# A change to a kernel

A Trainium2 kernel in Tile for eight cores. Each change is traced through the code before it is run; then its result is given, and at the end why.

## The inputs

From the reference program:

~~~python
D_MODEL = 2048
BATCH = 1
SEQ = 256
DEPTH = 1
MEM_TOKENS = 256
HEAD_DIM = 64
N_Q_HEADS = 16
N_KV_HEADS = 4
Q_PER_KV = N_Q_HEADS // N_KV_HEADS
ATTN_WIDTH = N_Q_HEADS * HEAD_DIM
KV_WIDTH = N_KV_HEADS * HEAD_DIM
WINDOW = 128
BLOCK = 128
ROPE_THETA = 10000.0
CONV_WIDTH = 1024
CONV_K = 3
X_HEADS = 4
X_HEAD_DIM = 128
X_WIDTH = X_HEADS * X_HEAD_DIM
FFN_HIDDEN = -(-(8 * D_MODEL) // (3 * 256)) * 256
EPS = 1e-6
IN_SIZES = (ATTN_WIDTH, KV_WIDTH, KV_WIDTH, CONV_WIDTH, CONV_WIDTH, CONV_WIDTH, D_MODEL, D_MODEL)
IN_WIDTH = ATTN_WIDTH + 2 * KV_WIDTH + 3 * CONV_WIDTH + 2 * D_MODEL
kernel_name = "hybrid_gated_swa_shortconv_xattn_block"
_drawn_inputs = setup_float32
def setup_float32(seed: int = 0) -> dict:
    key = jax.random.key(0)
    ks = jax.random.split(key, 20)
    f32 = jnp.float32
    def w(k, shape, fan_in):
        return jax.random.normal(k, shape, f32) * (fan_in ** -0.5)
    def gain(k, shape):
        return 1.0 + 0.01 * jax.random.normal(k, shape, f32)
    return {
        "x": jax.random.normal(ks[0], (BATCH, SEQ, D_MODEL), f32),
        "mem": jax.random.normal(ks[1], (BATCH, MEM_TOKENS, D_MODEL), f32),
        "g_mix": gain(ks[2], (DEPTH, D_MODEL)),
        "w_in": w(ks[3], (DEPTH, D_MODEL, IN_WIDTH), D_MODEL),
        "conv_w": w(ks[4], (DEPTH, CONV_K, CONV_WIDTH), CONV_K),
        "attn_sinks": 0.5 * jax.random.normal(ks[5], (DEPTH, N_Q_HEADS), f32),
        "w_attn_proj": w(ks[6], (DEPTH, ATTN_WIDTH, D_MODEL), ATTN_WIDTH),
        "w_conv_proj": w(ks[7], (DEPTH, CONV_WIDTH, D_MODEL), CONV_WIDTH),
        "w_mix_out": w(ks[8], (DEPTH, D_MODEL, D_MODEL), D_MODEL),
        "g_xattn": gain(ks[9], (DEPTH, D_MODEL)),
        "g_mem": gain(ks[10], (DEPTH, D_MODEL)),
        "w_xq": w(ks[11], (DEPTH, D_MODEL, X_WIDTH), D_MODEL),
        "w_xkv": w(ks[12], (DEPTH, D_MODEL, 2 * X_WIDTH), D_MODEL),
        "w_xo": w(ks[13], (DEPTH, X_WIDTH, D_MODEL), X_WIDTH),
        "g_ffn": gain(ks[14], (DEPTH, D_MODEL)),
        "w_ffn_in": w(ks[15], (DEPTH, D_MODEL, 2 * FFN_HIDDEN), D_MODEL),
        "w_ffn_out": w(ks[16], (DEPTH, FFN_HIDDEN, D_MODEL), FFN_HIDDEN),
        "g_final": gain(ks[17], (D_MODEL,)),
    }
def setup_float32(seed=0):
    import zlib
    import numpy as np
    out = dict(_drawn_inputs(seed))
    spreads = {}
    factors = {'g_mix': 5.835,
     'attn_sinks': 200.0,
     'g_xattn': 64.0,
     'g_mem': 64.0,
     'g_ffn': 200.0,
     'g_final': 179.84}
    for name, (base, spread) in spreads.items():
        noise = np.random.default_rng([zlib.crc32(name.encode()), seed]).standard_normal(out[name].shape)
        drawn = base * np.exp(spread * noise) if base else spread * noise
        out[name] = __import__('jax').numpy.asarray(drawn.astype(out[name].dtype))
    for name, factor in factors.items():
        out[name] = (out[name] * factor).astype(out[name].dtype)
    return out
def setup_inputs():
    return {k: jnp.asarray(v).astype(jnp.bfloat16) for k, v in setup_float32(0).items()}
~~~

## The kernel

This version passes the check below.

~~~python
import numpy as np
from concourse import mybir
import concourse.bass as bass
BF = mybir.dt.bfloat16
F32 = mybir.dt.float32
FH = mybir.dt.float16
FR = mybir.dt.float32r
ACT = mybir.ActivationFunctionType
OP = mybir.AluOpType
AX = mybir.AxisListType
G8 = [list(range(8))]
ALL = ("core_a", "core_b", "hbm")
EPS = 1e-6
def input_shard_spec():
    return {
        "attn_sinks": (None, ALL),
        "conv_w": (None, None, ALL),
        "w_attn_proj": (None, None, ALL),
        "w_conv_proj": (None, None, ALL),
        "w_mix_out": (None, None, ALL),
        "w_xq": (None, ALL, None),
        "w_xkv": (None, None, ALL),
        "w_xo": (None, None, ALL),
        "w_ffn_out": (None, ALL, None),
    }
def _consts():
    inv = 10000.0 ** (-np.arange(32, dtype=np.float64) / 32)
    ang = np.arange(256, dtype=np.float64)[None, :] * inv[:, None]
    cos, sin = np.cos(ang), np.sin(ang)
    c = np.concatenate([cos, cos, cos, cos], 0)
    s = np.concatenate([-sin, sin, -sin, sin], 0)
    pq = np.zeros((128, 128))
    dk = np.zeros((128, 128))
    pk = np.zeros((128, 128))
    for d in range(128):
        pq[d + 32 if d % 64 < 32 else d - 32, d] = 1.0
        e = d % 64
        dk[e, d] = 1.0
        pk[e + 32 if e < 32 else e - 32, d] = 1.0
    k = np.arange(128)
    own = np.where(k[None, :] > k[:, None], 1.0, 0.0)
    prev = np.where(k[None, :] <= k[:, None], 1.0, 0.0)
    return np.eye(128).astype(np.float32), np.concatenate([c, s, pq, dk, pk, prev, own], 1).astype(np.float16)
def kernel(tc, ins, outs):
    nc = tc.nc
    out = outs[0]
    pe, dve, act, pool, sp = nc.tensor, nc.vector, nc.scalar, nc.gpsimd, nc.sync
    pid = sp.partition_id()
    eye_np, const_np = _consts()
    eye_d = nc.inline_tensor(eye_np, name="eye_c")
    const_d = nc.inline_tensor(const_np, name="const_c")
    def dep(after, before):
        tc.add_manual_dep(
            after.ins, before.ins.name,
            mybir.DependencyInfo(mybir.DependencyClass.Sync, mybir.DependencyReason.DATA), reason="")
    with tc.sbuf_pool(name="big", bufs=1) as big, tc.sbuf_pool(name="sm", bufs=1) as sm, \
            tc.psum_pool(name="ps", bufs=8) as pp, \
            tc.manual_schedule(engines={mybir.EngineType.SP, mybir.EngineType.PE,
                                        mybir.EngineType.Activation, mybir.EngineType.DVE}):
        KB = 1024
        def bt(shape, dt, name, off):
            return big.tile(shape, dt, name=name, offset=int(off * KB))
        def st(shape, dt, name, bufs=1, tag=None):
            return sm.tile(shape, dt, name=name, tag=tag or name, bufs=bufs)
        cur = {"ea": 120.0, "eb": 108.0, "ec": 164.0, "rx": 168.0, "ffn": 60.0, "wg": 104.0, "lt": 156.0}
        size = {F32: 4, FR: 4, BF: 2, FH: 2}
        def rt(region, shape, dt, name):
            n = size[dt]
            for d in shape[1:]:
                n *= d
            o = cur[region]
            cur[region] = o + -(-n // 32) * 32 / KB
            return bt(shape, dt, name, o)
        def bank(shape, dt, name):
            return pp.tile(shape, dt, name=name, tag="bank")
        def tmp(name):
            return st([128, 256], F32, name, bufs=6, tag="tmp")
        def tt(eng, o, a, b, op):
            return eng.tensor_tensor(o, a, b, op=op)
        act.preload_act_table_set("natural_log_exp_and_others")
        eye32 = st([128, 128], F32, "eye32")
        pm = st([16, 128], BF, "pm")
        prm = st([67, 128], BF, "prm")
        xn = bt([128, 2, 2048], BF, "xn", 0)
        x_v = ins["x"][0].rearrange("(h p) c -> p h c", p=128)
        def vec(n):
            return (ins[n] if n == "g_final" else ins[n][0]).rearrange("(k p) -> k p", p=128)
        sp.dma_start(out=eye32[:], in_=eye_d[:, :])
        act.dma_start(out=pm[:], in_=vec("g_mix"))
        for c in range(4):
            sp.dma_start(out=xn[:, :, 512 * c:512 * c + 512], in_=x_v[:, :, 512 * c:512 * c + 512])
        w_in = ins["w_in"][0].rearrange("(k p) c -> p k c", p=128)
        wcv = [bt([128, 16, 128], BF, f"wcv{i}", 40 + 4 * i) for i in range(3)]
        wq = bt([128, 16, 128], BF, "wq", 52)
        wkv = bt([128, 16, 128], BF, "wkv", 56)
        wg = bt([128, 2, 16, 256], BF, "wg", 60)
        cst = rt("ea", [128, 1152], FH, "cst")
        sinkb = st([128, 2], BF, "sinkb")
        def ld_conv(i):
            sp.dma_start(out=wcv[i][:], in_=w_in[:, :, bass.ds(pid * 128 + 1536 + 1024 * i, 128)])
        ld_conv(0)
        sp.dma_start(out=wkv[:, :, 0:64], in_=w_in[:, :, bass.ds((pid // 2) * 64 + 1024, 64)])
        sp.dma_start(out=wkv[:, :, 64:128], in_=w_in[:, :, bass.ds((pid // 2) * 64 + 1280, 64)])
        sp.dma_start(out=wq[:], in_=w_in[:, :, bass.ds(pid * 128, 128)])
        sp.dma_start(out=cst[:], in_=const_d[:, :])
        for i, n in enumerate(["g_mem", "g_xattn", "g_ffn", "g_final"]):
            sp.dma_start(out=prm[16 * i:16 * i + 16, :], in_=vec(n))
        sp.dma_start(out=prm[64:67, :], in_=ins["conv_w"][0])
        sp.dma_start(out=sinkb[:], in_=ins["attn_sinks"][0].partition_broadcast(128))
        ld_conv(1)
        ld_conv(2)
        def ld_gate(i):
            for k in range(2):
                sp.dma_start(out=wg[:, i, 8 * k:8 * k + 8, :], in_=w_in[:, 8 * k:8 * k + 8, bass.ds(pid * 256 + 4608 + 2048 * i, 256)])
        ld_gate(0)
        ld_gate(1)
        memn = bt([128, 2, 2048], BF, "memn", 0)
        m_v = ins["mem"][0].rearrange("(h p) c -> p h c", p=128)
        for c in range(2):
            sp.dma_start(out=memn[:, :, 1024 * c:1024 * c + 1024], in_=m_v[:, :, 1024 * c:1024 * c + 1024])
        xon = st([128, 2, 256], BF, "xon")
        sp.dma_start(out=xon[:], in_=x_v[:, :, bass.ds(pid * 256, 256)])
        wcp = bt([128, 8, 256], BF, "wcp", 112)
        wap = bt([128, 8, 256], BF, "wap", 116)
        wxkv = bt([128, 16, 128], BF, "wxkv", 108)
        wmix = bt([128, 16, 256], BF, "wmix", 120)
        mix_v = ins["w_mix_out"][0].rearrange("(k p) c -> p k c", p=128)
        wxq = bt([128, 2, 512], BF, "wxq", 164)
        wxo = bt([128, 4, 256], BF, "wxo", 166)
        w1t = [bt([128, 2, 1408], BF, f"w1t{i}", (40 + 5.5 * i) if i < 3 else (76 + 5.5 * (i - 3))) for i in range(8)]
        w2t = [bt([128, 2048], BF, f"w2t{i}", 4 * i) for i in range(6)]
        f_v = ins["w_ffn_in"][0].rearrange("(k p) (a c) -> p k a c", p=128, a=2)
        def ld(dst, srcv, gate=None):
            d = sp.dma_start(out=dst, in_=srcv)
            if gate is not None:
                dep(d, gate)
        def ld_ffn_in(i, gate=None):
            for a, dst, off, n in ((0, 0, 0, 704), (1, 768, 0, 640), (1, 704, 640, 64)):
                ld(w1t[i][:, :, dst:dst + n], f_v[:, 2 * i:2 * i + 2, a, bass.ds(pid * 704 + off, n)], gate if dst == 0 else None)
        cva = bt([128, 8, 2, 256], BF, "cva", 128)
        ata = bt([128, 8, 256], BF, "ata", 136)
        msa = bt([128, 2, 2, 8, 2, 128], BF, "msa", 140)
        eqr = [rt("rx", [128, 8, 80], F32, f"eqr{h}") for h in range(2)]
        oxa = [rt("rx", [128, 8, 64], BF, f"oxa{h}") for h in range(2)]
        kva = bt([128, 8, 2, 256], BF, "kva", 156)
        u3a = [rt("rx", [128, 8, 258], BF, f"u3a{h}") for h in range(2)]
        ccm = tc.collective(replica_groups=G8, shared_outs=[msa[:], kva[:], cva[:], ata[:]] + [t[:] for t in eqr + oxa + u3a], sems=13)
        cc = ccm.__enter__()
        AG = dict(repeat="R p f -> S p R f")
        A2A = dict(rearrange="R p (S f) -> S p R f", sizes={"S": 8})
        nsem = [0]
        def send(dst, srcv, acq, **kw):
            i = nsem[0]
            nsem[0] += 1
            inc = cc.remote_dma_broadcast_einops(dst, srcv, remote_sem=cc.sems[i], **kw)
            cc.wait_inc(cc.sems[i], inc, acquire=[acq])
        eyeb = st([128, 128], BF, "eyeb")
        eyeh = st([128, 128], FH, "eyeh")
        ones32 = st([128, 128], F32, "ones32")
        epst = st([128, 1], F32, "epst")
        dve.memset(ones32[:], 1.0)
        dve.memset(epst[:], EPS)
        dve.tensor_copy(eyeb[:], eye32[:])
        dve.tensor_copy(eyeh[:], eye32[:])
        pm_ps = bank([128, 16], BF, "pm_ps")
        pe.transpose(pm_ps[:], pm[:], eyeb[0:16, 0:16])
        g_mix = st([128, 16], F32, "g_mix")
        dve.tensor_copy(g_mix[:], pm_ps[:])
        def load_T8(nat, q, g, hi, lo, nm):
            tps = [bank([128, 4, 2, 128], BF, f"{nm}tp{q}{i}") for i in range(2)]
            for k in range(8):
                for h in range(2):
                    kk = 8 * q + k
                    pe.transpose(tps[k % 2][:, k // 2, h, :], nat[:, h, kk * 128:kk * 128 + 128], eyeb[:])
            for k in range(8):
                kk = 8 * q + k
                srcv = tps[k % 2][:, k // 2, :, :].rearrange("p h f -> p (h f)")
                act.activation(hi[:, kk, :], srcv, ACT.Copy, scale=g[:, kk:kk + 1])
                dve.scalar_tensor_tensor(lo[:, kk, :], srcv, g[:, kk:kk + 1], hi[:, kk, :], op0=OP.mult, op1=OP.subtract)
        def rsq(dst, srcv, nm):
            ln = st(list(dst.shape), F32, f"{nm}lnv")
            act.activation(ln[:], srcv, ACT.Ln, scale=1.0 / 2048, bias=epst[:])
            act.activation(dst, ln[:], ACT.Exp, scale=-0.5)
        def diag(r, n, nm):
            dg = tmp(f"{nm}dg")
            for h in range(n):
                dve.tensor_scalar(dg[:, 128 * h:128 * h + 128], eye32[:], r[:, h:h + 1], None, op0=OP.mult)
            return dg
        def row_bcast(dg, n, nm):
            rp = bank([128, 128 * n], F32, f"{nm}rp")
            pe.matmul(rp[:], ones32[:], dg[:, 0:128 * n], start=True, stop=True)
            R = st([128, 128 * n], F32, f"{nm}R")
            act.copy(R[:], rp[:])
            return R
        def sumsq(nat, nm):
            ss = st([128, 2], F32, f"{nm}ss")
            for h in range(2):
                act.activation(nat[:, h, :], nat[:, h, :], ACT.Square, accum_out=ss[:, h:h + 1])
            r = st([128, 2], F32, f"{nm}r")
            rsq(r[:], ss[:], nm)
            return r
        def acc(p, w, u, n0, n):
            for k in range(16):
                mm = pe.matmul(p, w(k), u[:, k, :], start=(n0 + k == 0), stop=(n0 + k == n - 1))
            return mm
        def sigmoid_(t, shape_sl):
            act.activation(t, t, ACT.Exp, scale=-1.0)
            act.activation(t, t, ACT.Ln, bias=1.0)
            act.activation(shape_sl, t, ACT.Exp, scale=-1.0)
        uh = bt([128, 16, 256], FH, "uh", 8)
        ul = bt([128, 16, 256], FH, "ul", 16)
        ur = bt([128, 16, 256], FR, "ur", 24)
        for q in range(2):
            load_T8(xn, q, g_mix, uh, ul, "x")
            for i in range(2):
                ks = slice(8 * q + 4 * i, 8 * q + 4 * i + 4)
                tt(pool, ur[:, ks, :], uh[:, ks, :], ul[:, ks, :], OP.add)
        r1 = sumsq(xn, "x")
        mask = st([128, 256], BF, "mask")
        dve.tensor_scalar(mask[:], cst[:, 896:1152], -1e30, None, op0=OP.mult)
        dg1 = diag(r1, 2, "x")
        z_ps = bank([128, 256], F32, "z_ps")
        acc(z_ps[:], lambda k: wcv[0][:, k, :], uh, 0, 32)
        acc(z_ps[:], lambda k: wcv[0][:, k, :], ul, 16, 32)
        kv_ps = bank([128, 256], F32, "kv_ps")
        acc(kv_ps[:], lambda k: wkv[:, k, :], uh, 0, 16)
        q_ps = bank([128, 256], F32, "q_ps")
        acc(q_ps[:], lambda k: wq[:, k, :], uh, 0, 16)
        R = row_bcast(dg1, 2, "x")
        qraw, kraw = rt("eb", [128, 256], FH, "qraw"), rt("eb", [64, 256], FH, "kraw")
        act.copy(kraw[:], kv_ps[0:64, :])
        act.activation(qraw[:], q_ps[:], ACT.Copy, scale=0.125)
        gb_ps = bank([128, 256], F32, "gb_ps")
        acc(gb_ps[:], lambda k: wcv[1][:, k, :], uh, 0, 32)
        prm_ps = bank([128, 67], BF, "prm_ps")
        pe.transpose(prm_ps[:], prm[:], eyeb[0:67, 0:67])
        kd = bank([128, 2, 256], F32, "kd")
        Pq, Dk, Pk = cst[:, 512:640], cst[:, 640:768], cst[:, 768:896]
        pe.matmul(kd[:, 0, :], Dk[0:64, :], kraw[:], start=True, stop=True)
        pe.matmul(kd[:, 1, :], Pk[0:64, :], kraw[:], start=True, stop=True)
        qrot = bank([128, 256], F32, "qrot")
        pe.matmul(qrot[:], Pq, qraw[:], start=True, stop=True)
        cosR, sinR = rt("ea", [128, 256], F32, "cosR"), rt("ea", [128, 256], F32, "sinR")
        tt(dve, cosR[:], cst[:, 0:256], R[:], OP.mult)
        tt(dve, sinR[:], cst[:, 256:512], R[:], OP.mult)
        vT = rt("eb", [128, 256], BF, "vT")
        tt(dve, vT[64:128, :], kv_ps[64:128, :], R[64:128, :], OP.mult)
        qT, kT = rt("eb", [128, 256], FH, "qT"), rt("eb", [128, 256], FH, "kT")
        t1, t2, t3, t4 = tmp("t1"), tmp("t2"), tmp("t3"), tmp("t4")
        tt(dve, t3[:], kd[:, 0, :], cosR[:], OP.mult)
        tt(dve, t4[:], kd[:, 1, :], sinR[:], OP.mult)
        tt(dve, kT[:], t3[:], t4[:], OP.add)
        tt(dve, t1[:], qraw[:], cosR[:], OP.mult)
        tt(dve, t2[:], qrot[:], sinR[:], OP.mult)
        tt(dve, qT[:], t1[:], t2[:], OP.add)
        zr = rt("ea", [128, 256], F32, "zr")
        tt(dve, zr[:], z_ps[:], R[:], OP.mult)
        prmT = st([128, 67], F32, "prmT")
        act.copy(prmT[:], prm_ps[:])
        g_mem, cw = prmT[:, 0:16], prmT[:, 64:67]
        sk4 = st([128, 2, 2], F32, "sk4")
        act.copy(sk4[:], sinkb[:].unsqueeze(2).broadcast_to([128, 2, 2]))
        sk = sk4[:].rearrange("p a b -> p (a b)")
        acc(gb_ps[:], lambda k: wcv[1][:, k, :], ul, 16, 32)
        vtp = bank([128, 2, 64], BF, "vtp")
        for b in range(2):
            pe.transpose(vtp[:, b, :], vT[64:128, 128 * b:128 * b + 128], eyeb[64:128, 64:128])
        v2 = rt("eb", [128, 2, 2, 64], BF, "v2")
        for b in range(2):
            act.copy(v2[:, :, b, :], vtp[:])
        gc_ps = bank([128, 256], F32, "gc_ps")
        acc(gc_ps[:], lambda k: wcv[2][:, k, :], uh, 0, 32)
        gbr = rt("ea", [128, 256], F32, "gbr")
        tt(dve, gbr[:], gb_ps[:], R[:], OP.mult)
        mx = st([128, 4], F32, "mx")
        S = []
        for h in range(2):
            s = bank([128, 384], F32, f"S{h}")
            S.append(s)
            hs = slice(64 * h, 64 * h + 64)
            pe.matmul(s[:, 0:128], qT[hs, 0:128], kT[hs, 0:128], start=True, stop=False)
            pe.matmul(s[:, 0:128], eyeb[:], mask[:, 128:256], start=False, stop=True)
            pe.matmul(s[:, 128:384], qT[hs, 128:256], kT[hs, :], start=True, stop=False)
            pe.matmul(s[:, 128:384], eyeb[:], mask[:], start=False, stop=True)
            dve.tensor_reduce(mx[:, 2 * h:2 * h + 1], s[:, 0:128], axis=AX.X, op=OP.max)
            dve.tensor_reduce(mx[:, 2 * h + 1:2 * h + 2], s[:, 128:384], axis=AX.X, op=OP.max)
        m4, nm4, dse, es4, sum4, rd4 = [st([128, 4], F32, f"sm{i}") for i in range(6)]
        tt(dve, m4[:], mx[:], sk, OP.max)
        dve.tensor_scalar(nm4[:], m4[:], -1.0, None, op0=OP.mult)
        tt(dve, dse[:], sk, m4[:], OP.subtract)
        acc(gc_ps[:], lambda k: wcv[2][:, k, :], ul, 16, 32)
        P = [rt("ec", [128, 384], FH, f"P{h}") for h in range(2)]
        act.activation(es4[:], dse[:], ACT.Exp)
        for h in range(2):
            for b in range(2):
                sl = slice(0, 128) if b == 0 else slice(128, 384)
                i = 2 * h + b
                act.activation(P[h][:, sl], S[h][:, sl], ACT.Exp, bias=nm4[:, i:i + 1], accum_out=sum4[:, i:i + 1])
        wgr = bt([128, 2, 16, 256], FR, "wgr", 76)
        for k in range(2):
            pool.tensor_copy(wgr[:, 0, 8 * k:8 * k + 8, :], wg[:, 0, 8 * k:8 * k + 8, :])
        for k in range(2):
            pool.tensor_copy(wgr[:, 1, 8 * k:8 * k + 8, :], wg[:, 1, 8 * k:8 * k + 8, :])
        tt(dve, rd4[:], sum4[:], es4[:], OP.add)
        dve.reciprocal(rd4[:], rd4[:])
        PN = [rt("ec", [128, 384], FH, f"PN{h}") for h in range(2)]
        for h in range(2):
            for b in range(2):
                sl = slice(0, 128) if b == 0 else slice(128, 384)
                dve.tensor_scalar(PN[h][:, sl], P[h][:, sl], rd4[:, 2 * h + b:2 * h + b + 1], None, op0=OP.mult)
        cz = rt("ea", [128, 258], F32, "cz")
        pool.memset(cz[:, 0:2], 0.0)
        gcr, y0, y1 = tmp("gcr"), tmp("y0"), tmp("y1")
        tt(dve, gcr[:], gc_ps[:], R[:], OP.mult)
        tt(dve, cz[:, 2:258], zr[:], gcr[:], OP.mult)
        dve.tensor_scalar(y0[:], cz[:, 0:256], cw[:, 0:1], None, op0=OP.mult)
        dve.scalar_tensor_tensor(y1[:], cz[:, 1:257], cw[:, 1:2], y0[:], op0=OP.mult, op1=OP.add)
        dve.scalar_tensor_tensor(y0[:], cz[:, 2:258], cw[:, 2:3], y1[:], op0=OP.mult, op1=OP.add)
        yf = tmp("yf")
        tt(dve, yf[:], y0[:], gbr[:], OP.mult)
        cvs = rt("ec", [128, 2, 256], BF, "cvs")
        dve.tensor_copy(cvs[:, 0, :], yf[:])
        tt(dve, cvs[:, 1, :], yf[:], cvs[:, 0, :], OP.subtract)
        sig = [st([128, 2, 256], F32, f"sig{i}") for i in range(2)]
        gate_mm = []
        g_pss = {}
        def gate(i, j):
            g_ps = g_pss[i, j] = bank([128, 256], F32, f"g_ps{i}{j}")
            gate_mm.append(acc(g_ps[:], lambda k: wgr[:, i, k, 128 * j:128 * j + 128], ur, 0, 16))
        def gate_evac(i, j):
            t = tmp(f"gt{i}{j}")
            tt(dve, t[:], g_pss[i, j][:], R[:], OP.mult)
            dve.tensor_scalar(t[:], t[:], -44.0, None, op0=OP.max)
            sigmoid_(t[:], sig[i][:, j, :])
        send(cva[:].rearrange("p r a f -> p r (a f)"), cvs[:].rearrange("p a f -> p (a f)"), cva[:], **AG)
        gate(0, 0)
        pT_ps = bank([128, 6, 128], FH, "pT_ps")
        for h in range(2):
            for j in range(3):
                pe.transpose(pT_ps[:, 3 * h + j, :], PN[h][:, 128 * j:128 * j + 128], eyeh[:])
        pT = st([128, 6, 128], FH, "pT")
        act.copy(pT[:], pT_ps[:])
        gate(1, 0)
        o_ps = bank([128, 2, 256], F32, "o_ps")
        v2f = v2[:].rearrange("p a b f -> p a (b f)")
        for h in range(2):
            pe.matmul(o_ps[:, h, 0:128], v2f[:, 0, :], pT[:, 3 * h, :], start=True, stop=True)
            pe.matmul(o_ps[:, h, 128:256], v2f[:, 0, :], pT[:, 3 * h + 1, :], start=True, stop=False)
            pe.matmul(o_ps[:, h, 128:256], v2f[:, 1, :], pT[:, 3 * h + 2, :], start=False, stop=True)
        ats = rt("eb", [128, 256], BF, "ats")
        act.copy(ats[0:64, :], o_ps[0:64, 0, :])
        act.copy(ats[64:128, :], o_ps[64:128, 1, :])
        send(ata[:], ats[:], ata[:], **AG)
        gate(0, 1)
        gate_evac(0, 0)
        gate_evac(1, 0)
        mT = bt([128, 16, 256], FR, "mT", 8)
        for q in range(2):
            mtp = [bank([128, 4, 2, 128], BF, f"mtp{q}{i}") for i in range(2)]
            for i in range(2):
                for k in range(4):
                    for h in range(2):
                        kk = 8 * q + 4 * i + k
                        pe.transpose(mtp[i][:, k, h, :], memn[:, h, kk * 128:kk * 128 + 128], eyeb[:])
                act.copy(mT[:, 8 * q + 4 * i:8 * q + 4 * i + 4, :], mtp[i][:].rearrange("p k h f -> p k (h f)"))
            if q == 0:
                gate(1, 1)
                gate_evac(0, 1)
        gate_evac(1, 1)
        xo_ps = bank([128, 2, 2, 128], BF, "xo_ps")
        for e in range(2):
            for h in range(2):
                pe.transpose(xo_ps[:, h, e, :], xon[:, h, 128 * e:128 * e + 128], eyeb[:])
        xo = st([128, 2, 2, 128], BF, "xo")
        act.copy(xo[:], xo_ps[:])
        gown = st([128, 3, 2], F32, "gown")
        pidv = dve.partition_id()
        for i in range(3):
            dve.tensor_copy(gown[:, i, :], prmT[:, bass.ds(pidv * 2 + 16 + 16 * i, 2)])
        ld(wcp[:], ins["w_conv_proj"][0].rearrange("(k p) c -> p k c", p=128))
        ld(wap[:], ins["w_attn_proj"][0].rearrange("(k p) c -> p k c", p=128))
        ld(wxkv[:], ins["w_xkv"][0].rearrange("(k p) c -> p k c", p=128))
        for i in range(2):
            ld(wmix[:, 8 * i:8 * i + 8, :], mix_v[:, 8 * i:8 * i + 8, :], gate_mm[2])
        ld(wxq[:], ins["w_xq"][0].rearrange("(k p) c -> p k c", p=128))
        ld(wxo[:], ins["w_xo"][0].rearrange("(k p) c -> p k c", p=128))
        ld_ffn_in(0, gate_mm[3])
        msp = [rt("wg", [128, 2, 2, 128], BF, f"msp{h}") for h in range(2)]
        mark = {}
        def proj(h, j):
            tk = slice(128 * h, 128 * h + 128)
            js = slice(128 * j, 128 * j + 128)
            yy = bank([128, 2, 128], F32, f"yy{h}{j}")
            for a in range(2):
                for k in range(8):
                    mm = pe.matmul(yy[:, 1, :], wcp[:, k, js], cva[:, k, a, tk], start=(a == 0 and k == 0), stop=(a == 1 and k == 7))
                    mark.setdefault(f"proj{h}{j}", mm)
            for k in range(8):
                pe.matmul(yy[:, 0, :], wap[:, k, js], ata[:, k, tk], start=(k == 0), stop=(k == 7))
            a1, a2, a3 = [tmp(f"a{i}{h}{j}") for i in range(3)]
            tt(dve, a1[:, 0:128], yy[:, 1, :], sig[1][:, j, tk], OP.mult)
            tt(dve, a2[:, 0:128], yy[:, 0, :], sig[0][:, j, tk], OP.mult)
            tt(dve, a3[:, 0:128], a1[:, 0:128], a2[:, 0:128], OP.add)
            dve.tensor_copy(msp[h][:, j, 0, :], a3[:, 0:128])
            tt(dve, msp[h][:, j, 1, :], a3[:, 0:128], msp[h][:, j, 0, :], OP.subtract)
            send(msa[:, h, j].rearrange("p r a t -> p r (a t)"), msp[h][:, j].rearrange("p a t -> p (a t)"), msa[:, h, j], **AG)
        wkr = bt([128, 16, 128], FR, "wkr", 32)
        for k in range(16):
            pool.tensor_scalar(wkr[:, k, :], wxkv[:, k, :], g_mem[:, k:k + 1], None, op0=OP.mult)
        def kv_mm():
            p = bank([128, 256], F32, "kvx_ps")
            acc(p[:], lambda k: wkr[:, k, :], mT, 0, 16)
            dgm = diag(sumsq(memn, "m"), 2, "m")
            Rm = row_bcast(dgm, 2, "m")
            kvf = tmp("kvf")
            tt(dve, kvf[:], p[:], Rm[:], OP.mult)
            kvs = st([128, 2, 256], BF, "kvs")
            dve.tensor_copy(kvs[:, 0, :], kvf[:])
            tt(dve, kvs[:, 1, :], kvf[:], kvs[:, 0, :], OP.subtract)
            send(kva[:].rearrange("p r a f -> p r (a f)"), kvs[:].rearrange("p a f -> p (a f)"), kva[:], **AG)
        vx = rt("wg", [128, 2, 4, 128], BF, "vx")
        def v_nat():
            for m in range(2):
                vt_ps = bank([128, 4, 128], BF, f"vt_ps{m}")
                for h in range(4):
                    pe.transpose(vt_ps[:, h, :], kva[:, 4 + h, 0, 128 * m:128 * m + 128], eyeb[:])
                act.copy(vx[:, m, :, :], vt_ps[:])
        h1 = [rt("ffn", [128, 2, 128], F32, f"h1{h}") for h in range(2)]
        qhl = [st([128, 2, 4, 32], BF, f"qhl{h}") for h in range(2)]
        srq = [rt("ffn", [128, 4, 32], F32, f"srq{h}") for h in range(2)]
        for h in range(2):
            pool.memset(qhl[h][:], 0.0)
            pool.memset(srq[h][:], 1.0)
        mps = [None, None]
        def mix(h, e, js=(0, 1)):
            if e == 0 and js[0] == 0:
                mps[h] = bank([128, 2, 128], F32, f"mp{h}")
            n = 16 * js[0]
            for j in js:
                for r in range(8):
                    for a in range(2):
                        mm = pe.matmul(mps[h][:, e, :], wmix[:, 2 * r + j, 128 * e:128 * e + 128], msa[:, h, j, r, a, :],
                                       start=(n == 0), stop=(n == 31))
                        mark.setdefault(f"mix{h}{e}", mm)
                        n += 1
        u2s = [rt("ffn", [128, 2, 2, 128], BF, f"u2{h}") for h in range(2)]
        eqs = [bt([128, 8, 5, 16], F32, f"eqs{h}", 57) for h in range(2)]
        def mk_u2(h):
            u2, u2f, sq = u2s[h], tmp(f"u2f{h}"), tmp(f"sq2{h}")
            u2v = u2f[:].rearrange("p (e t) -> p e t", e=2)
            for e in range(2):
                tt(dve, h1[h][:, e, :], mps[h][:, e, :], xo[:, h, e, :], OP.add)
                dve.tensor_scalar(u2v[:, e, :], h1[h][:, e, :], gown[:, 0, e:e + 1], None, op0=OP.mult)
                dve.tensor_copy(u2[:, 0, e, :], u2v[:, e, :])
                tt(dve, u2[:, 1, e, :], u2v[:, e, :], u2[:, 0, e, :], OP.subtract)
                act.activation(sq[:, 128 * e:128 * e + 128], h1[h][:, e, :], ACT.Square)
            tt(dve, eqs[h][:, :, 4, :], sq[:, 0:128].rearrange("p (s t) -> p s t", s=8), sq[:, 128:256].rearrange("p (s t) -> p s t", s=8), OP.add)
        def xq(h):
            qp = bank([128, 4, 128], F32, f"qp{h}")
            for g in range(4):
                n = 0
                for e in range(2):
                    for a in range(2):
                        pe.matmul(qp[:, g, :], wxq[:, e, 128 * g:128 * g + 128], u2s[h][:, a, e, :], start=(n == 0), stop=(n == 3))
                        n += 1
            act.copy(eqs[h][:, :, 0:4, :].rearrange("p s g t -> p g s t"), qp[:].rearrange("p g (s t) -> p g s t", s=8))
            send(eqr[h][:], eqs[h][:].rearrange("p s g t -> p (s g t)"), eqr[h][:], **A2A)
        sc = 128 ** -0.5
        h2 = [rt("ffn", [128, 2, 128], F32, f"h2{h}") for h in range(2)]
        pxs = [rt("ffn", [128, 256], BF, f"pxn{h}") for h in range(2)]
        def scores(h):
            qs = st([128, 5, 16], F32, f"qs{h}")
            dve.tensor_reduce(qs[:].rearrange("p g t -> p (g t)"), eqr[h][:].rearrange("p r f -> p f r"), axis=AX.X, op=OP.add)
            dve.tensor_copy(qhl[h][:, 0, :, 0:16], qs[:, 0:4, :])
            act.copy(srq[h][:, :, 0:16], qs[:, 4:5, :].broadcast_to([128, 4, 16]))
            tt(dve, qhl[h][:, 1, :, 0:16], qs[:, 0:4, :], qhl[h][:, 0, :, 0:16], OP.subtract)
            sx = bank([128, 256], F32, f"sx{h}")
            r2_ps = bank([128, 1], F32, f"r2_ps{h}")
            for n, (a, b) in enumerate(((0, 0), (0, 1), (1, 0))):
                for g in range(4):
                    mm = pe.matmul(sx[32 * g:32 * g + 32, :], qhl[h][:, a, g, :], kva[:, g, b, :], start=(n == 0), stop=(n == 2),
                                   tile_position=(0, 32 * g), skip_group_check=True)
                    mark.setdefault(f"sx{h}", mm)
            pe.matmul(r2_ps[:], srq[h][:].rearrange("p g t -> p (g t)"), ones32[:, 0:1], start=True, stop=True)
            scl = st([128, 1], F32, f"scl{h}")
            rsq(scl[:], r2_ps[:], f"r2{h}")
            mxx, nmx, smx, rdx = [st([128, 1], F32, f"mx{i}{h}") for i in range(4)]
            dve.tensor_reduce(mxx[:], sx[:], axis=AX.X, op=OP.max)
            dve.tensor_scalar(scl[:], scl[:], sc, None, op0=OP.mult)
            dve.tensor_scalar(nmx[:], mxx[:], scl[:], -1.0, op0=OP.mult, op1=OP.mult)
            px = st([128, 256], F32, f"px{h}", tag="px")
            act.activation(px[:], sx[:], ACT.Exp, scale=scl[:], bias=nmx[:], accum_out=smx[:])
            dve.reciprocal(rdx[:], smx[:])
            dve.tensor_scalar(pxs[h][:], px[:], rdx[:], None, op0=OP.mult)
        def xattn_o(h):
            pxT_ps = bank([128, 2, 128], BF, f"pxT_ps{h}")
            for m in range(2):
                pe.transpose(pxT_ps[:, m, :], pxs[h][:, 128 * m:128 * m + 128], eyeb[:])
            pxT = rt("ffn", [128, 2, 128], BF, f"pxT{h}")
            dve.tensor_copy(pxT[:], pxT_ps[:])
            ox_ps = bank([128, 4, 16], F32, f"ox_ps{h}")
            for g in range(4):
                for m in range(2):
                    pe.matmul(ox_ps[:, g, :], vx[:, m, g, :], pxT[:, m, 32 * g:32 * g + 16], start=(m == 0), stop=(m == 1))
            ox = st([128, 4, 16], BF, f"ox{h}")
            dve.tensor_copy(ox[:], ox_ps[:])
            send(oxa[h][:], ox[:].rearrange("p g t -> p (g t)"), oxa[h][:], **AG)
        u3s = [rt("ffn", [128, 258], BF, f"u3s{h}") for h in range(2)]
        h2b = [rt("ffn", [128, 2, 128], BF, f"h2b{h}") for h in range(2)]
        def xo_mm(h):
            y_ps = bank([128, 2, 128], F32, f"y_ps{h}")
            for e in range(2):
                for g in range(4):
                    mm = pe.matmul(y_ps[:, e, :], wxo[:, g, 128 * e:128 * e + 128],
                                   oxa[h][:].rearrange("p r (g t) -> p g r t", g=4)[:, g], start=(g == 0), stop=(g == 3))
                    mark.setdefault(f"xo{h}", mm)
            sq = tmp(f"sq3{h}")
            r3_ps = bank([128, 1], F32, f"r3_ps{h}")
            for e in range(2):
                es = slice(128 * e, 128 * e + 128)
                tt(dve, h2[h][:, e, :], h1[h][:, e, :], y_ps[:, e, :], OP.add)
                act.activation(sq[:, es], h2[h][:, e, :], ACT.Square)
                dve.tensor_scalar(u3s[h][:, es], h2[h][:, e, :], gown[:, 1, e:e + 1], None, op0=OP.mult)
                pe.matmul(r3_ps[:], sq[:, es], ones32[:, 0:1], start=(e == 0), stop=(e == 1))
            dve.tensor_copy(u3s[h][:, 256:257], r3_ps[:])
            tt(dve, u3s[h][:, 257:258], r3_ps[:], u3s[h][:, 256:257], OP.subtract)
            send(u3a[h][:], u3s[h][:], u3a[h][:], **AG)
        hid = rt("ffn", [128, 2, 6, 128], BF, "hid")
        R3 = [None, None]
        dg3 = [None, None]
        def mk_R3a(h):
            ss1 = st([128, 1], F32, f"ss1{h}")
            dve.tensor_reduce(ss1[:], u3a[h][:, :, 256:258], axis=AX.XY, op=OP.add)
            r3 = st([128, 1], F32, f"r3{h}")
            rsq(r3[:], ss1[:], f"r3{h}")
            dg3[h] = diag(r3, 1, f"r3{h}")
        def mk_R3b(h):
            R3[h] = row_bcast(dg3[h], 1, f"r3{h}")
        pgs = {}
        def ffn_mm(h, c2, parts=(0, 1, 2, 3)):
            if (h, c2) not in pgs:
                pgs[h, c2] = bank([128, 2, 2, 128], F32, f"pgu{h}{c2}")
            pgu = pgs[h, c2]
            for part in parts:
                i, a = part // 2, part % 2
                c = 2 * c2 + i
                if c == 5 and a == 1:
                    continue
                off = 640 if c == 5 else 768 * a + 128 * c
                for k in range(16):
                    mm = pe.matmul(pgu[:, a, i, :], w1t[k // 2][:, k % 2, off:off + 128],
                                   u3a[h][:, k // 2, (k % 2) * 128:(k % 2) * 128 + 128], start=(k == 0), stop=(k == 15))
                    mark.setdefault(f"ffn{h}{c2}", mm)
        def ffn_act(h, c2):
            pgu, R3h = pgs[h, c2], R3[h]
            a_, e_ = tmp(f"fa{h}{c2}"), tmp(f"fe{h}{c2}")
            av, ev = [t[:].rearrange("p (i t) -> p i t", i=2) for t in (a_, e_)]
            if c2 < 2:
                tt(dve, av, pgu[:, 0], R3h[:].unsqueeze(1).broadcast_to([128, 2, 128]), OP.mult)
                dve.tensor_scalar(e_[:], a_[:], -44.0, None, op0=OP.max)
                sigmoid_(e_[:], e_[:])
                tt(dve, a_[:], a_[:], pgu[:, 1].rearrange("p i t -> p (i t)"), OP.mult)
                tt(dve, hid[:, h, 2 * c2:2 * c2 + 2, :], av, ev, OP.mult)
            else:
                ub = rt("ffn", [64, 128], F32, f"ub{h}")
                act.copy(ub[:], pgu[64:128, 0, 1, :])
                for i, n in ((0, 128), (1, 64)):
                    tt(dve, av[0:n, i, :], pgu[0:n, 0, i, :], R3h[0:n, :], OP.mult)
                    dve.tensor_scalar(ev[0:n, i, :], av[0:n, i, :], -44.0, None, op0=OP.max)
                    sigmoid_(ev[0:n, i, :], ev[0:n, i, :])
                    tt(dve, av[0:n, i, :], av[0:n, i, :], pgu[:, 1, 0, :] if i == 0 else ub[:], OP.mult)
                    tt(dve, hid[0:n, h, 4 + i, :], av[0:n, i, :], ev[0:n, i, :], OP.mult)
        pool.memset(hid[64:128, :, 5, :], 0.0)
        proj(0, 0)
        proj(0, 1)
        ld_ffn_in(1, mark["proj00"])
        ld_ffn_in(2, mark["proj01"])
        kv_mm()
        ld_ffn_in(3, mark["proj01"])
        mix(0, 0)
        mix(0, 1)
        mk_u2(0)
        proj(1, 0)
        ld_ffn_in(4, mark["mix00"])
        xq(0)
        proj(1, 1)
        ld_ffn_in(5, mark["mix01"])
        v_nat()
        scores(0)
        ld_ffn_in(6, mark["proj11"])
        mix(1, 0)
        xattn_o(0)
        ld_ffn_in(7, mark["mix10"])
        mix(1, 1, (0,))
        xo_mm(0)
        mix(1, 1, (1,))
        mk_u2(1)
        xq(1)
        ffn_mm(0, 0, (0, 1))
        scores(1)
        ffn_mm(0, 0, (2, 3))
        mk_R3a(0)
        xattn_o(1)
        ffn_mm(0, 1, (0,))
        mk_R3b(0)
        ffn_act(0, 0)
        ffn_mm(0, 1, (1,))
        xo_mm(1)
        ffn_mm(0, 1, (2, 3))
        ffn_act(0, 1)
        ffn_mm(0, 2)
        pool.memset(w2t[5][64:128, :], 0.0)
        for c in range(6):
            nr = 128 if c < 5 else 64
            ld(w2t[c][0:nr, :], ins["w_ffn_out"][0, 128 * c:128 * c + nr, :], mark["ffn02"] if c == 0 else None)
        ffn_act(0, 2)
        ffn_mm(1, 0)
        mk_R3a(1)
        ffn_mm(1, 1, (0, 1))
        mk_R3b(1)
        ffn_act(1, 0)
        ffn_mm(1, 1, (2, 3))
        ffn_act(1, 1)
        ffn_mm(1, 2)
        ffn_act(1, 2)
        ccm.__exit__(None, None, None)
        fp = [bt([128, 2, 8, 128], BF, f"fp{h}", 128 + 4 * h) for h in range(2)]
        fr = [bt([128, 2, 8, 128], BF, f"fr{h}", 140 + 4 * h) for h in range(2)]
        oa = [bt([128, 8, 258], BF, f"oa{h}", 108 + 4.5 * h) for h in range(2)]
        nsem[0] = 0
        ccm = tc.collective(replica_groups=G8, shared_outs=[t[:] for t in fr + oa], sems=6)
        cc = ccm.__enter__()
        on = [rt("lt", [128, 258], BF, f"on{h}") for h in range(2)]
        y4 = [rt("lt", [128, 2, 128], BF, f"y4{h}") for h in range(2)]
        for h in range(2):
            pool.tensor_copy(h2b[h][:], h2[h][:])
        def out_part(h, e, qs=(0, 1)):
            for q in qs:
                mp = bank([128, 4, 128], F32, f"fo{h}{e}{q}")
                for i in range(4):
                    dt = (q * 4 + i) * 2 + e
                    for k in range(6):
                        pe.matmul(mp[:, i, :], w2t[k][:, 128 * dt:128 * dt + 128], hid[:, h, k, :], start=(k == 0), stop=(k == 5))
                tt(dve, fp[h][:, e, 4 * q:4 * q + 4, :], mp[:], R3[h][:].unsqueeze(1).broadcast_to([128, 4, 128]), OP.mult)
            if qs[-1] == 1:
                send(fr[h][:, e], fp[h][:, e].rearrange("p s t -> p (s t)"), fr[h][:, e], **A2A)
        fin, sq4 = {}, {}
        def fin_a(h, e):
            fs = bank([128, 128], F32, f"fs{h}{e}")
            pe.matmul(fs[:], eyeb[:], h2b[h][:, e, :], start=True, stop=False)
            for r in range(8):
                pe.matmul(fs[:], eyeb[:], fr[h][:, e, r, :], start=False, stop=(r == 7))
            sq4[h, e] = tmp(f"sq4{h}{e}")
            act.activation(sq4[h, e][:, 0:128], fs[:], ACT.Square)
            dve.tensor_scalar(y4[h][:, e, :], fs[:], gown[:, 2, e:e + 1], None, op0=OP.mult)
        def fin_b(h, e):
            if e == 0:
                fin[h] = (bank([128, 2, 128], BF, f"yT_ps{h}"), bank([128, 1], F32, f"r4_ps{h}"))
            yT_ps, r4_ps = fin[h]
            pe.matmul(r4_ps[:], sq4[h, e][:, 0:128], ones32[:, 0:1], start=(e == 0), stop=(e == 1))
            pe.transpose(yT_ps[:, e, :], y4[h][:, e, :], eyeb[:])
            if e == 1:
                act.copy(on[h][:, 0:256], yT_ps[:].rearrange("p e d -> p (e d)"))
                dve.tensor_copy(on[h][:, 256:257], r4_ps[:])
                tt(dve, on[h][:, 257:258], r4_ps[:], on[h][:, 256:257], OP.subtract)
                send(oa[h][:], on[h][:], oa[h][:], **AG)
        def store_half(h):
            ss1 = st([128, 1], F32, f"s41{h}")
            dve.tensor_reduce(ss1[:], oa[h][:, :, 256:258], axis=AX.XY, op=OP.add)
            r4 = st([128, 1], F32, f"r4{h}")
            rsq(r4[:], ss1[:], f"r4{h}")
            res = bt([128, 8, 256], BF, f"res{h}", 117.5 + 4 * h)
            dve.tensor_scalar(res[:, 0:5], oa[h][:, 0:5, 0:256], r4[:], None, op0=OP.mult)
            act.activation(res[:, 5:8], oa[h][:, 5:8, 0:256], ACT.Copy, scale=r4[:])
            sp.dma_start(out=out[0, 128 * h:128 * h + 128, :], in_=res[:].rearrange("p r d -> p (r d)"))
        out_part(0, 0)
        out_part(0, 1)
        out_part(1, 0)
        fin_a(0, 0)
        fin_a(0, 1)
        out_part(1, 1, (0,))
        fin_b(0, 0)
        fin_b(0, 1)
        out_part(1, 1, (1,))
        fin_a(1, 0)
        fin_b(1, 0)
        fin_a(1, 1)
        fin_b(1, 1)
        store_half(0)
        ccm.__exit__(None, None, None)
        store_half(1)
~~~

## The check

Each version is built for the chip and then run in the instruction-level simulator with its race detector on. The run must end, and the outputs must be finite and agree with the reference within bounds. A version can fail by a data race, a semaphore race, a deadlock, NaN or inf, wrong values, a read of memory that it has not written, or a refusal by the build. The simulator fills memory that was never written with NaN and refuses most reads of bytes that still belong to an earlier tile. Tile gives a tile its slot at its first write; tiles of one tag take their slots in the order in which the code first writes them, while other ready work may be reordered; a deadlock over slots is found when the kernel is built.

## Change 1, to the kernel above

~~~diff
--- before.py
+++ after.py
@@ -127,7 +127,7 @@
         mix_v = ins["w_mix_out"][0].rearrange("(k p) c -> p k c", p=128)
         wxq = bt([128, 2, 512], BF, "wxq", 164)
         wxo = bt([128, 4, 256], BF, "wxo", 166)
-        w1t = [bt([128, 2, 1408], BF, f"w1t{i}", (40 + 5.5 * i) if i < 3 else (76 + 5.5 * (i - 3))) for i in range(8)]
+        w1t = [bt([128, 2, 1408], BF, f"w1t{i}", (40, 45.5, 51)[i] if i < 3 else (76 + 5.5 * (i - 3))) for i in range(8)]
         w2t = [bt([128, 2048], BF, f"w2t{i}", 4 * i) for i in range(6)]
         f_v = ins["w_ffn_in"][0].rearrange("(k p) (a c) -> p k a c", p=128, a=2)
         def ld(dst, srcv, gate=None):
@@ -355,6 +355,7 @@
         gate_evac(0, 0)
         gate_evac(1, 0)
         mT = bt([128, 16, 256], FR, "mT", 8)
+        wkr = bt([128, 16, 128], FR, "wkr", 48)
         for q in range(2):
             mtp = [bank([128, 4, 2, 128], BF, f"mtp{q}{i}") for i in range(2)]
             for i in range(2):
@@ -366,6 +367,8 @@
             if q == 0:
                 gate(1, 1)
                 gate_evac(0, 1)
+                for k in range(16):
+                    dve.tensor_scalar(wkr[:, k, :], wxkv[:, k, :], g_mem[:, k:k + 1], None, op0=OP.mult)
         gate_evac(1, 1)
         xo_ps = bank([128, 2, 2, 128], BF, "xo_ps")
         for e in range(2):
@@ -381,10 +384,9 @@
         ld(wap[:], ins["w_attn_proj"][0].rearrange("(k p) c -> p k c", p=128))
         ld(wxkv[:], ins["w_xkv"][0].rearrange("(k p) c -> p k c", p=128))
         for i in range(2):
-            ld(wmix[:, 8 * i:8 * i + 8, :], mix_v[:, 8 * i:8 * i + 8, :], gate_mm[2])
+            ld(wmix[:, 8 * i:8 * i + 8, :], mix_v[:, 8 * i:8 * i + 8, :], gate_mm[3])
         ld(wxq[:], ins["w_xq"][0].rearrange("(k p) c -> p k c", p=128))
         ld(wxo[:], ins["w_xo"][0].rearrange("(k p) c -> p k c", p=128))
-        ld_ffn_in(0, gate_mm[3])
         msp = [rt("wg", [128, 2, 2, 128], BF, f"msp{h}") for h in range(2)]
         mark = {}
         def proj(h, j):
@@ -404,12 +406,12 @@
             dve.tensor_copy(msp[h][:, j, 0, :], a3[:, 0:128])
             tt(dve, msp[h][:, j, 1, :], a3[:, 0:128], msp[h][:, j, 0, :], OP.subtract)
             send(msa[:, h, j].rearrange("p r a t -> p r (a t)"), msp[h][:, j].rearrange("p a t -> p (a t)"), msa[:, h, j], **AG)
-        wkr = bt([128, 16, 128], FR, "wkr", 32)
-        for k in range(16):
-            pool.tensor_scalar(wkr[:, k, :], wxkv[:, k, :], g_mem[:, k:k + 1], None, op0=OP.mult)
         def kv_mm():
             p = bank([128, 256], F32, "kvx_ps")
-            acc(p[:], lambda k: wkr[:, k, :], mT, 0, 16)
+            mm_kv = acc(p[:], lambda k: wkr[:, k, :], mT, 0, 16)
+            mark["kv"] = mm_kv
+            return p
+        def kv_fin(p):
             dgm = diag(sumsq(memn, "m"), 2, "m")
             Rm = row_bcast(dgm, 2, "m")
             kvf = tmp("kvf")
@@ -560,6 +562,7 @@
                 dve.tensor_scalar(e_[:], a_[:], -44.0, None, op0=OP.max)
                 sigmoid_(e_[:], e_[:])
                 tt(dve, a_[:], a_[:], pgu[:, 1].rearrange("p i t -> p (i t)"), OP.mult)
+                tt(dve, av, av, R3h[:].unsqueeze(1).broadcast_to([128, 2, 128]), OP.mult)
                 tt(dve, hid[:, h, 2 * c2:2 * c2 + 2, :], av, ev, OP.mult)
             else:
                 ub = rt("ffn", [64, 128], F32, f"ub{h}")
@@ -569,25 +572,28 @@
                     dve.tensor_scalar(ev[0:n, i, :], av[0:n, i, :], -44.0, None, op0=OP.max)
                     sigmoid_(ev[0:n, i, :], ev[0:n, i, :])
                     tt(dve, av[0:n, i, :], av[0:n, i, :], pgu[:, 1, 0, :] if i == 0 else ub[:], OP.mult)
+                    tt(dve, av[0:n, i, :], av[0:n, i, :], R3h[0:n, :], OP.mult)
                     tt(dve, hid[0:n, h, 4 + i, :], av[0:n, i, :], ev[0:n, i, :], OP.mult)
         pool.memset(hid[64:128, :, 5, :], 0.0)
         proj(0, 0)
         proj(0, 1)
-        ld_ffn_in(1, mark["proj00"])
-        ld_ffn_in(2, mark["proj01"])
-        kv_mm()
+        kvp = kv_mm()
         ld_ffn_in(3, mark["proj01"])
         mix(0, 0)
+        ld_ffn_in(0, mark["kv"])
+        kv_fin(kvp)
         mix(0, 1)
+        ld_ffn_in(4, mark["mix00"])
         mk_u2(0)
         proj(1, 0)
-        ld_ffn_in(4, mark["mix00"])
+        ld_ffn_in(5, mark["mix01"])
         xq(0)
         proj(1, 1)
-        ld_ffn_in(5, mark["mix01"])
+        ld_ffn_in(1, mark["proj10"])
         v_nat()
         scores(0)
-        ld_ffn_in(6, mark["proj11"])
+        ld_ffn_in(2, mark["proj11"])
+        ld_ffn_in(6, mark["sx0"])
         mix(1, 0)
         xattn_o(0)
         ld_ffn_in(7, mark["mix10"])
@@ -641,7 +647,8 @@
                     dt = (q * 4 + i) * 2 + e
                     for k in range(6):
                         pe.matmul(mp[:, i, :], w2t[k][:, 128 * dt:128 * dt + 128], hid[:, h, k, :], start=(k == 0), stop=(k == 5))
-                tt(dve, fp[h][:, e, 4 * q:4 * q + 4, :], mp[:], R3[h][:].unsqueeze(1).broadcast_to([128, 4, 128]), OP.mult)
+                act.copy(fp[h][:, e, 4 * q:4 * q + 2, :], mp[:, 0:2, :])
+                dve.tensor_copy(fp[h][:, e, 4 * q + 2:4 * q + 4, :], mp[:, 2:4, :])
             if qs[-1] == 1:
                 send(fr[h][:, e], fp[h][:, e].rearrange("p s t -> p (s t)"), fr[h][:, e], **A2A)
         fin, sq4 = {}, {}
@@ -670,9 +677,12 @@
             r4 = st([128, 1], F32, f"r4{h}")
             rsq(r4[:], ss1[:], f"r4{h}")
             res = bt([128, 8, 256], BF, f"res{h}", 117.5 + 4 * h)
-            dve.tensor_scalar(res[:, 0:5], oa[h][:, 0:5, 0:256], r4[:], None, op0=OP.mult)
-            act.activation(res[:, 5:8], oa[h][:, 5:8, 0:256], ACT.Copy, scale=r4[:])
-            sp.dma_start(out=out[0, 128 * h:128 * h + 128, :], in_=res[:].rearrange("p r d -> p (r d)"))
+            dve.tensor_scalar(res[:, 0:4], oa[h][:, 0:4, 0:256], r4[:], None, op0=OP.mult)
+            act.activation(res[:, 4:6], oa[h][:, 4:6, 0:256], ACT.Copy, scale=r4[:])
+            pool.tensor_scalar(res[:, 6:8], oa[h][:, 6:8, 0:256], r4[:], None, op0=OP.mult)
+            for i in range(2):
+                sp.dma_start(out=out[0, 128 * h:128 * h + 128, 1024 * i:1024 * i + 1024],
+                             in_=res[:, 4 * i:4 * i + 4].rearrange("p r d -> p (r d)"))
         out_part(0, 0)
         out_part(0, 1)
         out_part(1, 0)
@@ -683,9 +693,9 @@
         fin_b(0, 1)
         out_part(1, 1, (1,))
         fin_a(1, 0)
+        store_half(0)
         fin_b(1, 0)
         fin_a(1, 1)
         fin_b(1, 1)
-        store_half(0)
         ccm.__exit__(None, None, None)
         store_half(1)
~~~

### Trace

1. The hunks in order.
   - `w1t` offsets: the formula for `i < 3` becomes the tuple `(40, 45.5, 51)`.
   - `wkr` is declared before the `mT` loop, at 48 instead of 32.
   - Sixteen `dve.tensor_scalar` writes of `wkr` from `wxkv` and `g_mem` are put in the `q == 0` branch of that loop.
   - The `wmix` loads are gated on `gate_mm[3]`, and `ld_ffn_in(0, ...)` leaves this place.
   - The pool loop that wrote `wkr` is removed. `kv_mm` is split into `kv_mm` and `kv_fin`, with a new `mark["kv"]`.
   - `ffn_act` gains a second multiply by `R3h` in both branches.
   - The calls to `ld_ffn_in` are reordered with new gates.
   - `out_part` drops the `R3` multiply and evacuates with one ACT copy and one DVE copy.
   - `store_half` splits `res` over DVE, ACT and Pool, with two stores.
   - `store_half(0)` moves up, before `fin_b(1, 0)`.

2. Offsets of `w1t`. The old formula gives 40, 45.5 and 51, and so does the tuple. Nothing changes.

3. New place of `wkr`. Its size is 16*128*4 = 8192 bytes, so it spans 48 to 56 KiB. Earlier tiles there are `wcv2` (48 to 52) and `wq` (52 to 56). Their last readers are the second `acc(gc_ps...)` and `acc(q_ps...)`, both earlier in the code. `mT` is 16 KiB at 8 to 24 and does not meet `wkr`. Later tiles on these bytes are `w1t1` (45.5 to 51) and `w1t2` (51 to 56.5), both loaded after `kv_mm()`. The placement closes.

4. Inputs of the new writes. Each trip is `dve.tensor_scalar(wkr[:, k, :], wxkv[:, k, :], g_mem[:, k:k + 1], ...)`. `g_mem` is `prmT[:, 0:16]`, written by `act.copy(prmT[:], prm_ps[:])` long before. The other input is `wxkv`, declared by `wxkv = bt([128, 16, 128], BF, "wxkv", 108)`. Who writes it before this line?

5. The only writer of `wxkv` in the kernel is `ld(wxkv[:], ins["w_xkv"][0].rearrange("(k p) c -> p k c", p=128))`. The diff shows it as an unchanged context line, after `gate_evac(1, 1)`, the `xo` transposes, `gown`, `ld(wcp...)` and `ld(wap...)`. The new loop runs inside `for q in range(2)` at `q == 0`, before all of these.
   - Trip k=0 reads `wxkv[:, 0, :]`, 256 bytes per partition from 108 KiB; no instruction traced so far has written that tile.
   - Trip k=7 reads 256 bytes from 109.75 KiB, equally unwritten.
   - Trip k=15 reads the last 256 bytes below 112 KiB, equally unwritten.
   - The helper `ld` issues its DMA at the call, so no deferred call puts the write earlier.

6. Could dependency tracking still make DVE wait for the load? Dependencies are traced from the access history in code order. At the DVE read, `wxkv` has no earlier write, so there is no read-after-write edge. The later load would instead be ordered after the read. DVE and SP are both listed in `tc.manual_schedule(engines=...)`, and `dep` is called only inside `ld` for a gate, with DMA instructions as `after`. No line reverses the order. The suspicion therefore does not close.

7. What lies in those bytes at that time? Region `eb` starts at 108.0: `qraw` takes 512 bytes, `kraw` 512, `vT` 512, `qT` 512, `kT` 512, `v2` 512 and `ats` 512, or 3.5 KiB in all. So 108 to 111.5 KiB holds attention tiles, and 111.5 to 112 KiB has no writer at all in the printed code so far. The slot would pass to `wxkv` at its first write, which has not happened. Trips 0 to 13 touch another tile's bytes and trips 14 and 15 touch bytes never written. The simulator refuses the first. The builder might instead stop on a tile with no slot; no printed line shows such a check.

8. Removed pool loop. It stood after the `wxkv` load, so its reads were legal. The new DVE writes replace all sixteen slices, so `acc(p[:], lambda k: wkr[:, k, :], mT, 0, 16)` has a writer for every slice, but one fed from unwritten data.

9. Gates of the loads. `mark["kv"]` is set before `ld_ffn_in(0, mark["kv"])`. `proj00` and `proj01` are followed by gate `proj01` for load 3, then `mix00` for load 4, `mix01` for load 5, `proj10` for load 1, `proj11` for load 2, `sx0` for load 6 and `mix10` for load 7. Every key exists at its use. Loads 0 to 7 are each issued once. `w1t0` at 40 to 45.5 overlaps `wcv0` and `wcv1`, whose matmuls are finished by then. Is `kvp` used by `kv_fin`? Yes, it is the returned bank. This closes.

10. The `R3` move. Before, `hid` held gate times up with one factor, and `out_part` multiplied by `R3`. Now `tt(dve, av, av, R3h...)` puts the second factor into `hid` before its BF cast. `R3` varies by token, and `hid` has tokens on its free axis. In `out_part` `hid` is the moving operand, so each output column carries the factor of its token and the algebra agrees. For `c2 == 2` the slice `R3h[0:n, :]` is [n, 128], matching `av[0:n, i, :]`. This closes.

11. `out_part`. `mp` is [128, 4, 128] F32, 2048 bytes, one bank. ACT reads columns 0:2 and DVE reads 2:4 of that bank. The Trainium skill's PSUM page says that two engines reading one bank and quadrant together collide, even in disjoint columns. Tile serializes two engines on one bank of a tensor, so this closes.

12. `store_half`. Slices 0:4, 4:6 and 6:8 cover all eight ranks. The Pool operands `oa`, `r4` and `res` are in SBUF, which the GPSIMD engine may reach. The stores take 4 ranks each, 1024 columns, and cover 2048. The early `store_half(0)` reads `oa[0]`, whose sender runs in `fin_b(0, 1)` before it on every core, so no cycle between cores follows. `res0` at 117.5 to 121.5 does not meet `oa1`, which ends at 112.5 + 4.03.

13. Weighing. The later hunks close. The fault at steps 4 to 7 is fixed by code order and holds on every schedule: `wkr` is computed from `wxkv` before its only load. It is met well before NaN could travel to an output, because the first trip reads bytes that belong to `eb` tiles. A refusal in the builder is the nearest alternative. The forecast is a read of memory not yet written for that tile.

Verdict before the run: it reads memory that it has not written, or goes out of bounds (chance of passing: 3 in 100).

### Result

The version read memory that it had not written, or went out of bounds.

~~~text
concourse.bass_interp.WorkerFailure: Worker process crashed during simulation: 1 (exit code 1), 2 (exit code 1), 3 (exit code 1), 4 (exit code 1), 5 (exit code 1), 6 (exit code 1), 7 (exit code 1), 8 (exit code 1)
Worker 1 raised RuntimeError: Attempt to read data for sbuf tensor wxkv_150 (id: 22) accessed memory that's potentially conflicting with
- qraw_351 (line 62, id: 64)
(The other workers' errors are in this exception's `raised`, and on stderr.)
~~~

## Trying a fix

Steps 4 to 7 found it: the moved DVE loop reads `wxkv_150` before its only load, and trip 0 meets `qraw_351` at 108 KiB. The load has to come before the loop, yet after `send(ata[:], ats[:], ...)`, the last use of the `eb` bytes.

~~~diff
--- before.py
+++ after.py
@@ -357,4 +357,5 @@
         mT = bt([128, 16, 256], FR, "mT", 8)
         wkr = bt([128, 16, 128], FR, "wkr", 48)
+        ld(wxkv[:], ins["w_xkv"][0].rearrange("(k p) c -> p k c", p=128))
         for q in range(2):
             mtp = [bank([128, 4, 2, 128], BF, f"mtp{q}{i}") for i in range(2)]
@@ -383,5 +384,4 @@
         ld(wcp[:], ins["w_conv_proj"][0].rearrange("(k p) c -> p k c", p=128))
         ld(wap[:], ins["w_attn_proj"][0].rearrange("(k p) c -> p k c", p=128))
-        ld(wxkv[:], ins["w_xkv"][0].rearrange("(k p) c -> p k c", p=128))
         for i in range(2):
             ld(wmix[:, 8 * i:8 * i + 8, :], mix_v[:, 8 * i:8 * i + 8, :], gate_mm[3])
~~~

The load becomes the first write of `wxkv`, waits for the `eb` tiles, and gives each DVE trip a write to wait for. SP and DVE now wait on the `ats` send, which needs only earlier work, so no cycle shows. Places and slot counts are unchanged. The remaining risk is a second fault among the reordered loads, the shifted `R3` product or the early `store_half(0)`, none of which has yet run to the end. Chance of passing: 85 in 100.

The patched version passed the check.

The run confirms that the build, the detectors and the output bounds accept the patched version; it was not run on a chip. The patch cures the fault: the load now precedes its readers and waits for the `eb` tiles. On SP the `wcp` and `wap` loads now stand behind that wait, an overlap given up; issuing both before it would likely avoid this. The other hunks were tested only together.

## Why change 1 failed

Tile traces dependencies in code order, so a read placed before the only writer of its tile has nothing to wait for, and the load can only come after it. The stated check decides the rest: most reads of bytes that still belong to an earlier tile are refused, and this DVE read was. Before the change the pool loop that wrote `wkr` stood after the load. A chip (not run) would be harmed: by the code, `wkr` would be computed from attention data and leftover bytes.

The trace in hindsight. Step 5 decided it by finding that the only `wxkv` load comes after the new loop, and step 7 by naming `qraw` in the first 512 bytes; both hold. Step 7 left open whether the builder would stop first; the result settles that the program was built and the read was refused in simulation. The first run did not test the closing of the later hunks in steps 9 to 12. The patched version ran them together and passed, which agrees with those steps but proves no hunk alone.

To carry over. When a computation is moved earlier, find the load or other write that fills each operand and confirm that it stands earlier in code order; if that write must move too, check which tiles use its bytes before and after its new place.
